# A change to a kernel

A Trainium2 kernel in Tile. Each change is traced through the code before it is run; then its result is given, and at the end why.

## The inputs

From the reference program:

~~~python
D_MODEL = 1024
BATCH = 1
SEQ = 256
DEPTH = 2
D_MIX = 1024
M_HEADS = 4
M_HEAD_DIM = 96
M_WIDTH = M_HEADS * M_HEAD_DIM
M_CHUNK = 128
CONV_WIDTH = 4
A_HEADS = 6
A_NOPE = 64
A_ROPE = 32
A_QK_DIM = A_NOPE + A_ROPE
A_V_DIM = 64
A_WIDTH = A_HEADS * A_V_DIM
A_Q_RANK = 256
A_KV_RANK = 128
ROPE_THETA = 10000.0
Q_BLOCK = 128
C_GROUPS = 4
C_GROUP_DIM = 64
C_WIDTH = C_GROUPS * C_GROUP_DIM
C_CHUNK = 128
IN_SIZES = (M_WIDTH, M_WIDTH, M_WIDTH, M_WIDTH, M_HEADS, M_HEADS,
            A_Q_RANK, A_KV_RANK, A_ROPE, C_WIDTH, C_WIDTH)
D_IN = 4 * M_WIDTH + 2 * M_HEADS + A_Q_RANK + A_KV_RANK + A_ROPE + 2 * C_WIDTH
N_GROUPS = 4
EXPERTS_PER_GROUP = 8
N_EXPERTS = N_GROUPS * EXPERTS_PER_GROUP
TOP_K = 2
D_EXPERT = 256
MOE_BLOCK = 256
EPS = 1e-6
DEPTH_2 = 1
HEAD_DIM = 64
N_HEADS_MOBA = 8
N_HEADS_SB = 8
WIDTH_MOBA = N_HEADS_MOBA * HEAD_DIM
WIDTH_SB = N_HEADS_SB * HEAD_DIM
MOBA_BLOCK = 256
MOBA_TOPK = 3
MOBA_Q_CHUNK = 16
SB_Q_BLOCK = 128
REL_BUCKETS = 32
def setup_inputs(seed=0):
    out = dict(first_inputs(seed))
    for name, value in second_inputs(seed + 1).items():
        if name != "x":
            out[name + "_2"] = value
    return out
def setup_inputs(seed=0):
    import zlib
    import numpy as np
    out = dict(_drawn_inputs(seed))
    spreads = {}
    factors = {'m_conv_b': 3.403,
     'a_q_norm': 4.251,
     'a_q_head_norm': 4.554,
     'a_k_head_norm': 3.703,
     'c_v_norm': 8.0,
     'mix_out_norm': 3.014,
     'ffn_norm': 2.776,
     'b_group': 7.808,
     'b_expert': 4.423,
     'norm_w_2': 8.0,
     'merge_gate_b_2': 41.656,
     'q_norm_w_2': 8.0,
     'k_norm_w_2': 8.0,
     'rel_bias_2': 5.98}
    for name, (base, spread) in spreads.items():
        noise = np.random.default_rng([zlib.crc32(name.encode()), seed]).standard_normal(out[name].shape)
        drawn = base * np.exp(spread * noise) if base else spread * noise
        out[name] = jnp.asarray(drawn.astype(out[name].dtype))
    for name, factor in factors.items():
        out[name] = (out[name] * factor).astype(out[name].dtype)
    return out
~~~

## The kernel

This version passes the check below. Parts that the changes do not touch are left out, as marked.

~~~python
import math
from contextlib import ExitStack
import numpy as np
import concourse.bass as bass
import concourse.tile as tile
from concourse import mybir
from concourse._compat import with_exitstack
F32 = mybir.dt.float32
F32R = mybir.dt.float32r
BF = mybir.dt.bfloat16
I32 = mybir.dt.int32
AF = mybir.ActivationFunctionType
OP = mybir.AluOpType
AX = mybir.AxisListType.X
PSUM = bass.MemoryType.PSUM
L = 2
D = 1024
NEG = -1e30
EPS = 1e-6
NE = 32
SLOTS = 64
LATE = 6
N8 = dict(w=5, hi=2, lo=2, h=2, a=6, b=3, y=1, x=1)
N2 = dict(a=2, b=3, c=5)
NPS = dict(acc=4, a=2, b=2)
EARLY = (6, 8, 10)
W_IN_CHUNKS = (256, 256, 256, 256, 200, 192, 192, 96, 256, 256, 256)
W_IN_OFF = [0]
for _c in W_IN_CHUNKS:
    W_IN_OFF.append(W_IN_OFF[-1] + _c)
VC = dict(attn=0, ffn=8, mix=16, conv_w=24, conv_b=56, gate=64, aq=66, akv=68, qh=69, kh=70, bs=71)
NVC = 75
RC = dict(qr=0, kr=32, cv=64, bias=320)
NRC = 356
ORDER2 = (0, 1, 2, 3, 4, 5, 8, 9, 10, 11, 12, 13, 6, 7, 14, 15, 16, 17, 18, 19, 20, 21, 22, 23)
CC = {}
_o = 0
for _n, _w in (("ident", 128), ("le", 128), ("iota", 64), ("desc8", 8), ("desc4", 4), ("neg_gt", 128),
               ("neg_lt", 128), ("neg_ge", 128), ("lt", 128), ("tri", 128), ("bucket", 384), ("freq", 16)):
    CC[_n] = (_o, _o + _w)
    _o += _w
NCC = _o
NKEEP = CC["neg_gt"][0]
V2 = dict(norm=0, gb=8, qn=24, kn=25, rel=26)
NV2 = 34
INV_FREQ = None
def consts_array():
    c = np.zeros((128, NCC), np.float32)
    def put(n, a):
        lo, hi = CC[n]
        c[:a.shape[0], lo:hi] = a
    p = np.arange(128)[:, None]
    f = np.arange(128)[None, :]
    put("ident", (p == f).astype(np.float32))
    put("neg_gt", np.where(p > f, NEG, 0).astype(np.float32))
    put("neg_lt", np.where(p < f, NEG, 0).astype(np.float32))
    put("neg_ge", np.where(p >= f, NEG, 0).astype(np.float32))
    put("le", (p <= f).astype(np.float32))
    put("lt", (p < f).astype(np.float32))
    put("tri", np.where(p >= f, -1, 0).astype(np.float32))
    m = np.arange(384)
    dist = 255 - m
    n = np.maximum(dist, 0)
    nf = np.maximum(n, 1).astype(np.float64)
    large = np.minimum(16 + (np.log(nf / 16) / math.log(8) * 16).astype(np.int64), 31)
    bucket = np.where(n < 16, n, large)
    oh = np.zeros((33, 384), np.float32)
# ... lines 68 to 75 left out
    put("freq", np.broadcast_to(inv, (128, 16)))
    return c
@with_exitstack
def block_kernel(ctx: ExitStack, tc: tile.TileContext, A, out, dbg=None):
    nc = tc.nc
    cp = ctx.enter_context(tc.tile_pool(name="consts", bufs=1))
    bp = ctx.enter_context(tc.tile_pool(name="big", bufs=1))
    sp = ctx.enter_context(tc.tile_pool(name="small", bufs=2))
    pp = ctx.enter_context(tc.tile_pool(name="psum", bufs=4, space=PSUM))
    dp = ctx.enter_context(tc.tile_pool(name="dram", bufs=1, space=bass.MemoryType.DRAM))
    def shaped(v, shape):
        if len(shape) == 3:
            return v.rearrange("p (a b) -> p a b", a=shape[1])
        if len(shape) == 4:
            return v.rearrange("p (a b c) -> p a b c", a=shape[1], b=shape[2])
        return v
    def big(tag, shape, dt=F32, name="b8"):
        n = int(np.prod(shape[1:]))
        assert n <= 2048
        t = bp.tile([128, 2048], dt, name=name, tag=f"b8_{tag}", bufs=N8[tag])
        return shaped(t[:, :n], shape)
    def bigs(tag, *shapes):
        t = bp.tile([128, 2048], F32, name="b8", tag=f"b8_{tag}", bufs=N8[tag])
        o, r = 0, []
        for sh in shapes:
            n = int(np.prod(sh[1:]))
            r.append(shaped(t[:, o:o + n], sh))
            o += n
        assert o <= 2048
        return r
    def mid(tag, shape, dt=F32, name="m2"):
        n = int(np.prod(shape[1:]))
        assert n <= 512
        t = bp.tile([128, 512], dt, name=name, tag=f"m2_{tag}", bufs=N2[tag])
        return shaped(t[:, :n], shape)
    shared = dict(o1="kr", o2="krs", rest="ka_", t8="kb_", slot="krr", wg="cos_qr", lg="sin_qr", lb="cos_kr", ab="sin_kr")
    def small(shape, dt=F32, name="t", bufs=1):
        return sp.tile(shape, dt, name=name, tag=shared.get(name, name), bufs=bufs)
    def mm(tag):
        return pp.tile([128, 512], F32, name="mm", tag=f"ps_{tag}", bufs=NPS[tag])
    def acc():
        return mm("acc")
    queue, loaded, nxt, lent = [], {}, [0], [False]
    free = ["w"] * N8["w"]
    def late(key, tag):
        return tag in ("x", "hi", "lo") and key[2] >= NE - LATE
    def pump():
        while nxt[0] < len(queue):
            key, ap = queue[nxt[0]]
            fit = [t for t in free if t == "w" or key[0] == "e" and not late(key, t)]
            if not fit:
                break
            tag = max(fit, key=lambda t: t != "w")
            free.remove(tag)
            t = bp.tile([128, 2048], F32, name="w", tag=f"b8_{tag}", bufs=N8[tag])
            nc.sync.dma_start(t[:, :ap.shape[1]], ap)
            loaded[key] = t[:, :ap.shape[1]], tag
            nxt[0] += 1
    def reclaim():
        free[:] = [t for t in free if t == "w"]
        lent[0] = False
    def lend(tag, n):
        lent[0] = True
        free.extend([tag] * n)
        pump()
    def take(key):
        return loaded[key][0]
    def done(*keys):
        for k in keys:
            t = loaded.pop(k)[1]
            if t == "w" or lent[0]:
                free.append(t)
        pump()
    def following(l):
        if l < L:
            return ("in", l, 0), A["w_in"][l][:, :8 * W_IN_OFF[1]]
        return ("in2", ORDER2[0]), A["w_in_2"][ORDER2[0]]
    for l in range(L):
        ex = []
        for i in range(NE // 2 + 1):
            for c in range(2):
                ex.extend((("e", l, e, c), A["w_e"][l, e, c]) for e in range(2 * i, min(2 * i + 2, NE)))
            ex.extend((("e", l, e, 2), A["w_e"][l, e, 2]) for e in range(max(2 * i - 2, 0), 2 * i))
        for i in range(len(W_IN_CHUNKS)):
            a, b = W_IN_OFF[i], W_IN_OFF[i + 1]
            if l == 0 or i:
                queue.append((("in", l, i), A["w_in"][l][:, 8 * a:8 * b]))
            if i == 1:
                queue.append((("u", l), A["w_u"][l]))
            if i in EARLY:
                queue.append(ex.pop(0))
        queue.extend((("out", l, i), A["w_out"][l][:, i * 2048:(i + 1) * 2048]) for i in range(4))
        ex.insert(len(ex) - 4, following(l + 1))
        queue.extend(ex)
    for i in ORDER2[1:]:
        queue.append((("in2", i), A["w_in_2"][i]))
    for n in ("w_up_a", "w_up_b"):
        for i in range(2):
            queue.append(((n, i), A[n][i]))
    for i in range(4):
        queue.append((("out2", i), A["w_out_2"][i]))
    split_keys = [k for k, _ in queue if k[0] not in "eu"]
    def split(w):
        n = w.shape[1]
        hi = big("hi", [128, n], F32R, name="whi")
        lo = big("lo", [128, n], F32R, name="wlo")
        for s_ in (slice(0, n // 2), slice(n // 2, n)):
            nc.scalar.activation(hi[:, s_], w[:, s_], AF.Copy)
            nc.vector.tensor_sub(lo[:, s_], w[:, s_], hi[:, s_].bitcast(F32))
        return hi, lo
    def bc(ap, axis, n):
        sh = list(ap.shape)
        sh.insert(axis, n)
        return ap.unsqueeze(axis).to_broadcast(sh)
    eng_i = [0]
    def copy(o, i):
        eng_i[0] ^= 1
        if eng_i[0]:
            nc.scalar.activation(o, i, AF.Copy)
        else:
            nc.vector.tensor_copy(o, i)
    def copy_scaled(o, i, s):
        eng_i[0] ^= 1
        if eng_i[0]:
            nc.scalar.activation(o, i, AF.Identity, bias=0.0, scale=s)
        else:
            nc.vector.tensor_scalar(o, i, s, None, op0=OP.mult)
    tap_n = [0]
    def tap(name, ap):
        if dbg is not None and name in dbg:
            nc.sync.dma_start(dbg[name], ap)
    def load_row(l):
        t = small([128, NRC], name="row", bufs=1)
        (nc.scalar if l else nc.sync).dma_start(t, A["row"][l:l + 1, :].to_broadcast([128, NRC]))
        row.append(t)
    C = cp.tile([128, NKEEP], F32, name="C")
    nc.scalar.dma_start(C[:, :128], A["consts"][:, :128])
    x = big("x", [128, 2, D], name="x")
    for j in range(2):
        nc.sync.dma_start(x[:, j], A["x"][j * 128:(j + 1) * 128])
    vec = [cp.tile([128, NVC], F32, name=f"vec{l}") for l in range(L)]
    nc.scalar.dma_start(vec[0], A["vec"][0])
    C0 = big("b", [128, NCC - NKEEP], name="C0")
    pos_i = cp.tile([128, 2], I32, name="pos_i")
    pump()
    v2 = cp.tile([128, NV2], F32, name="v2")
# ... lines 222 to 228 left out
    def cc(n):
        a, b = CC[n]
        return C[:, a:b] if b <= NKEEP else C0[:, a - NKEEP:b - NKEEP]
    ident = cc("ident")
    bfc = {n: cp.tile([128, 128], BF, name=f"bf_{n}") for n in ("ident", "neg_gt", "neg_lt", "neg_ge", "lt")}
    ones = cp.tile([128, 1], F32, name="ones")
    nc.vector.memset(ones, 1.0)
    nident = cp.tile([128, 4], F32, name="nident")
    nc.vector.tensor_scalar(nident[96:100], ident[96:100, 96:100], -1.0, None, op0=OP.mult)
    ones_bf = cp.tile([128, 1], BF, name="ones_bf")
    nc.vector.memset(ones_bf, 1.0)
    def rsqrt(v):
        n = v.shape[1]
        y, t = small([128, 24], name="rs_y", bufs=2)[:, :n], small([128, 24], name="rs_t", bufs=2)[:, :n]
        nc.vector.tensor_scalar(y.bitcast(I32), v.bitcast(I32), -0.5, 1597463007.0, op0=OP.mult, op1=OP.add)
        for i in range(3):
            nc.vector.scalar_tensor_tensor(t, y, -0.5, y, op0=OP.mult, op1=OP.mult)
            nc.vector.tensor_mul(t, t, v)
            nc.vector.scalar_tensor_tensor(v if i == 2 else y, t, 1.5, y, op0=OP.add, op1=OP.mult)
    def rsq(v, scale=1.0, eps=EPS):
        nc.vector.tensor_scalar(v, v, scale, eps, op0=OP.mult, op1=OP.add)
        rsqrt(v)
    dwide = dp.tile([128, 8, 384], F32, name="dwide")
    def bias_lines():
        relx = cp.tile([33, 8], F32, name="relx")
        nc.vector.tensor_copy(relx[:32], v2[:32, V2["rel"]:V2["rel"] + 8])
        nc.vector.memset(relx[32:33], 1.0)
        ps = mm("b")
        nc.tensor.matmul(ps[:8, :384], relx, cc("bucket")[:33], start=True, stop=True)
        line = mid("b", [128, 384], name="line")[:8]
        nc.vector.tensor_copy(line, ps[:8, :384])
        dline = dp.tile([8, 384], F32, name="dline")
        nc.scalar.dma_start(dline, line)
        nc.scalar.dma_start(dwide, bass.AP(tensor=dline.tensor, offset=dline.offset, ap=[[0, 128], [384, 8], [1, 384]]))
    sinT = cp.tile([128, 2, 16], F32, name="sinT")
    cosT = cp.tile([128, 2, 16], F32, name="cosT")
    def rope_tables():
        posf = cp.tile([128, 2], F32, name="posf")
# ... lines 267 to 271 left out
        BIG = 1.5 * 2.0 ** 23
# ... lines 273 to 284 left out
    def warm(n):
        ps = mm("b")
        for _ in range(n):
            nc.tensor.matmul(ps, ones_bf.to_broadcast([128, 128]), ones_bf.to_broadcast([128, 512]), start=True, stop=True)
    def add_x(po, scale=None):
        for n in range(2):
            for j in range(2):
                xa = x[:, j, n * 512:(n + 1) * 512]
                if scale is None:
                    nc.vector.tensor_add(xa, xa, po[j][n])
                else:
                    nc.vector.scalar_tensor_tensor(xa, po[j][n], scale, xa, op0=OP.mult, op1=OP.add)
    def square(s4, j, n):
        junk = mid("a", [128, 512], name="junk")
        nc.scalar.activation(junk, x[:, j, n * 512:(n + 1) * 512], AF.Square, scale=1.0 / 32,
                             accum_out=s4[:, j, n:n + 1])
    def norm(s4):
        r = small([128, 2], name="rx", bufs=2)
        nc.vector.scalar_tensor_tensor(r, s4[:, :, 0], EPS, s4[:, :, 1], op0=OP.add, op1=OP.add)
        rsqrt(r)
        return r
    def norm_stats():
        s4 = small([128, 2, 2], name="ss4")
        for n in range(2):
            for j in range(2):
                square(s4, j, n)
        return norm(s4)
    def across(r):
        ps = mm("b")
        for j in range(2):
            nc.tensor.matmul(ps[:, j * 128:(j + 1) * 128], r[:, j:j + 1].to_broadcast([128, 128]), ident, start=True,
                             stop=True)
        rb = small([128, 256], name="rb", bufs=1)
        nc.vector.tensor_copy(rb, ps[:, :256])
        return rb
    def transpose_x(gain):
        hT, lT = big("h", [128, 8, 256], F32R, name="hT"), big("h", [128, 8, 256], F32R, name="lT")
        for k2 in range(4):
            ps = mm("ab"[k2 % 2]).rearrange("p (a b) -> p a b", a=2)
            for a in range(2):
                k = 2 * k2 + a
                for j in range(2):
                    nc.tensor.transpose(ps[:, a, j * 128:(j + 1) * 128], x[:, j, k * 128:(k + 1) * 128], ident)
                hilo(hT[:, k], lT[:, k], ps[:, a], gain[:, k:k + 1])
        return hT, lT
    def hilo(h, l, src, scale):
        nc.scalar.activation(h, src, AF.Identity, bias=0.0, scale=scale)
        nc.vector.scalar_tensor_tensor(l, src, scale, h.bitcast(F32), op0=OP.mult, op1=OP.subtract)
    def mm3(ps, st, mv, first, last):
        nc.tensor.matmul(ps, st[0], mv[0], start=first, stop=False)
        nc.tensor.matmul(ps, st[0], mv[1], start=False, stop=False)
        nc.tensor.matmul(ps, st[1], mv[0], start=False, stop=last)
    def chan(ps, hT, w, c0, n, na=2, K=8):
        for k in range(K):
            for a in range(na):
                mm3(ps[:n, a], [t[:, k, c0 + a * n:c0 + (a + 1) * n] for t in w], [t[:, k] for t in hT],
                    k == 0 and a == 0, k == K - 1 and a == na - 1)
    def tokm(ps, hT, w, n, K=8):
        for k in range(K):
            for j in range(2):
                mm3(ps[:, j], [t[:, k, j * 128:(j + 1) * 128] for t in hT], [t[:, k, :n] for t in w],
                    k == 0 and j == 0, k == K - 1 and j == 1)
    ready = {}
    def prepare(key):
        if key not in ready:
            ready[key] = split(take(key))
            done(key)
    def chunks(key, k):
        prepare(key)
        i = split_keys.index(key) + 1
        if i < len(split_keys) and split_keys[i] in loaded and split_keys[i][:2] == key[:2]:
            prepare(split_keys[i])
        return [t.rearrange("p (k c) -> p k c", k=k) for t in ready.pop(key)]
    def mixer(l):
        if l:
            load_row(l)
        V, R = vec[l], row[l]
        def vc(n, w=1, lo=0, hi=128):
            return V[lo:hi, VC[n]:VC[n] + w]
        def win(i):
            return chunks(("in", l, i), 8)
# ... lines 366 to 390 left out
        w0 = win(0)
        pq = acc().rearrange("p (a b) -> p a b", a=2)
        chan(pq, hT, w0, 0, 128)
        cg, sq = bigs("a", [128, 3, 256], [128, 3, 256])
# ... lines 395 to 397 left out
        w1 = win(1)
        pk = acc().rearrange("p (a b) -> p a b", a=2)
        chan(pk, hT, w1, 0, 128)
        nc.scalar.activation(cg[:, 2], pk[:, 0], AF.Identity, bias=0.0, scale=vc("akv"))
# ... lines 402 to 498 left out
        for h3 in range(2):
            hs = range(3 * h3, 3 * h3 + 3)
            P = big("a", [128, 3, 384], name="P")
# ... lines 502 to 524 left out
            PT = big("a", [128, 3, 384], name="PT")
# ... lines 526 to 532 left out
        for j in range(2):
            ps = mm("a")[:, :384].rearrange("p (a b) -> p a b", a=6)
            for h in range(6):
                PT = PTs[h // 3][:, h % 3]
# ... lines 537 to 554 left out
        for i in range(2):
            w = win(2 + i)
            ps = acc().rearrange("p (a b) -> p a b", a=2)
            tokm(ps, hT, w, 256)
            xs = mid("c", [128, 2, 256], name="gx")
# ... lines 560 to 591 left out
        for ci, tiles in ((4, ((1, 100), (5, 100))), (5, ((4, 96), (2, 96))), (6, ((6, 96), (3, 96))),
                          (7, ((7, 96),))):
            w = win(ci)
            ps = acc().rearrange("p (a b) -> p a b", a=2)
            chan(ps, hT, w, 0, tiles[0][1], len(tiles))
            for a, (t, n) in enumerate(tiles):
                nc.vector.tensor_mul(cx[:n, t], ps[:n, a], rb[:n])
        G = slice(96, 100)
# ... lines 600 to 664 left out
        for i in range(3):
            w = win(8 + i)
            ps = acc().rearrange("p (a b) -> p a b", a=2)
            tokm(ps, hT, w, 256)
            nv = 192 if i < 2 else 0
            for j in range(2):
                if nv:
# ... lines 672 to 705 left out
        lend("a", N8["a"] - 1)
        po = [[acc() for n in range(2)] for j in range(2)]
        r_ = Router(l)
        lend("b", N8["b"] - 2)
        def product(i, j, n):
            mm3(po[j][n], [t[:, order[i], j * 128:(j + 1) * 128] for t in (yh, yl)],
                [t[:, i % 2, n * 512:(n + 1) * 512] for t in wo], i == 0, i == 7)
        for i, k in enumerate(order):
# ... lines 714 to 724 left out
        for j in range(2):
            for n in range(2):
                for i in (6, 7):
                    product(i, j, n)
                s_ = slice(n * 512, (n + 1) * 512)
                nc.vector.tensor_add(x[:, j, s_], x[:, j, s_], po[j][n])
                r_.tokens(j, n)
        tap(f"x_mix{l}", x)
        return r_.route()
    class Router:
        def __init__(self, l):
            self.l = l
            self.rw = mid("c", [128, 8, 36], name="rw")
            nc.scalar.dma_start(self.rw, A["w_r"][l].rearrange("p (k c) -> p k c", k=8))
            g = vec[l][:, VC["ffn"]:VC["ffn"] + 8]
            nc.vector.tensor_mul(self.rw, self.rw, bc(g, 2, 36))
            self.xT = big("a", [128, 8, 256], name="xT")
            self.xh = big("b", [128, 2, D], F32R, name="xh")
            self.xl = big("b", [128, 2, D], F32R, name="xl")
            self.s4 = small([128, 2, 2], name="ss4")
        def tokens(self, j, n):
# ... lines 746 to 753 left out
            if n:
                nc.scalar.activation(xT, ps, AF.Copy)
            else:
                nc.vector.tensor_copy(xT, ps)
            if n:
                for k in range(8):
                    nc.tensor.matmul(self.pl[:, j * 36:(j + 1) * 36], self.xT[:, k, j * 128:(j + 1) * 128], self.rw[:, k],
                                     start=k == 0, stop=k == 7)
            xh, xl = (t[:, j, n * 512:(n + 1) * 512] for t in (self.xh, self.xl))
            nc.scalar.activation(xh, xa, AF.Copy)
            nc.vector.tensor_sub(xl, xa, xh.bitcast(F32))
        def route(self):
            l, xh, xl, pt = self.l, self.xh, self.xl, self.pl
            R = row[l]
            warm(22)
# ... lines 769 to 783 left out
            def first(dst, vals, m, desc, lead):
# ... lines 785 to 790 left out
                for j in range(2):
                    nc.vector.tensor_mul(dst[:, j], dst[:, j], bc(desc, 1, 4) if lead == 3 else desc)
                yield
                nc.vector.tensor_reduce(m, dst, AX, OP.max)
# ... lines 795 to 797 left out
            def experts_of_groups():
                yield from first(o1, e0, m8, desc8, 3)
                nc.vector.scalar_tensor_tensor(rest.rearrange("p j g i -> p j (g i)"), o1.rearrange("p j g i -> p j (g i)"),
                                               -3e38, lb[:, :, 4:36], op0=OP.mult, op1=OP.add)
                yield
                yield from first(o2, rest, m8, desc8, 3)
# ... lines 804 to 821 left out
            nc.tensor.matmul(pr[:, 64:96], ones_bf.to_broadcast([128, 128]), ab[:, 1], start=False, stop=True)
            slot = t1([128, 2, 32], "slot")
            nc.vector.scalar_tensor_tensor(slot, pr[:, :64].rearrange("p (j e) -> p j e", j=2), 1.0, ab,
                                           op0=OP.add, op1=OP.mult)
            mc, mci = t1([128, 1], "mc"), t1([1, 1], "mci", I32)
            nc.vector.tensor_reduce(mc, pr[:, 64:96], AX, OP.max)
            nc.vector.tensor_copy(mci, mc[0:1])
            gm, gs, gp, m12, cf = (t1([128, 2], n) for n in ("gm", "gs", "gp", "m12", "cf"))
            gex, s12 = t1([128, 2, 4], "gex"), t1([128, 2, 2], "s12")
            nc.vector.tensor_reduce(gm, lg[:, :, 0:4], AX, OP.max)
            nc.vector.tensor_sub(gex, lg[:, :, 0:4], bc(gm, 2, 4))
            nc.scalar.activation(gex, gex, AF.Exp)
            nc.vector.tensor_reduce(gs, gex, AX, OP.add)
            nc.vector.tensor_mul(gex, gex, ohg)
            nc.vector.tensor_reduce(gp, gex, AX, OP.add)
            for i, t in enumerate((a1, a2)):
                t8 = small([128, 2, 32], name="t8", bufs=1)
                nc.vector.tensor_mul(t8, t, lg[:, :, 4:36])
                nc.vector.tensor_reduce(s12[:, :, i], t8, AX, OP.add)
            nc.vector.tensor_reduce(m12, s12, AX, OP.max)
            nc.vector.tensor_sub(s12, s12, bc(m12, 2, 2))
            nc.scalar.activation(s12, s12, AF.Exp)
            nc.vector.tensor_reduce(cf, s12, AX, OP.add)
            nc.vector.tensor_mul(cf, cf, gs)
            nc.vector.reciprocal(cf, cf)
            nc.vector.tensor_mul(cf, cf, gp)
            nc.vector.tensor_mul(s12, s12, bc(cf, 2, 2))
            nc.vector.tensor_mul(s12, s12, bc(r2, 2, 2))
            wg = t1([128, 2, 32], "wg")
            for j in range(2):
                nc.vector.tensor_scalar(wg[:, j], a1[:, j], s12[:, j, 0:1], None, op0=OP.mult)
                nc.vector.scalar_tensor_tensor(wg[:, j], a2[:, j], s12[:, j, 1:2], wg[:, j], op0=OP.mult, op1=OP.add)
            whl = t1([128, 2, NE // 2, 6], "whl", F32R)
            rb_ = bc(rh, 2, NE // 2)
            nc.gpsimd.tensor_copy(whl[:, :, :, 4], rb_)
            nc.gpsimd.tensor_tensor(whl[:, :, :, 5], rb_, whl[:, :, :, 4].bitcast(F32), op=OP.subtract)
            for j in range(2):
                w2 = wg[:, j].rearrange("p (i e) -> p i e", e=2)
                nc.vector.tensor_copy(whl[:, j, :, 0:4:2], w2)
                nc.vector.tensor_sub(whl[:, j, :, 1:4:2], w2, whl[:, j, :, 0:4:2].bitcast(F32))
            most = nc.values_load(mci[0:1, 0:1], min_val=0, max_val=256)
            lend("hi", N8["hi"])
            lend("lo", N8["lo"])
            lend("x", 1)
            return xh, xl, whl, slot, most
    def experts(l, xh, xl, whl, slot):
        nonlocal x
        g = vec[l][:, VC["ffn"]:VC["ffn"] + 8]
        po = [[acc() for n in range(2)] for j in range(2)]
        Ps, gts, hs = {}, {}, {}
        X = big("h", [128, 8, 256], name="X")
        yhl = big("h", [128, 2, 2, 512], F32R, name="yhl")
        def onehot(q):
            P = Ps[q] = mid("c", [128, 2, 256], F32R, name="P")
            for j in range(2):
                nc.vector.tensor_tensor(P[:, j].rearrange("p (e s) -> p e s", e=4), bc(cc("iota"), 1, 4),
                                        bc(slot[:, j, 4 * q:4 * q + 4], 2, SLOTS), op=OP.is_equal)
        def gates(q):
            P = Ps[q]
            pg = mm("a")
            for p in range(2):
                for j in range(2):
                    nc.tensor.matmul(pg[:, 6 * p:6 * p + 6], P[:, j, p * 128:(p + 1) * 128], whl[:, j, 2 * q + p],
                                     start=j == 0, stop=j == 1)
            gs4 = small([128, 2, 3, 2], name="gs4", bufs=2)
            nc.vector.tensor_copy(gs4, pg[:, :12].rearrange("p (q e i) -> p q e i", q=2, e=3))
            gt = gts[q] = small([128, 2, 2], name="gt2", bufs=2)
            for a in range(2):
                s_ = slice(64 * a, 64 * a + 64)
                v = gs4[s_, :, a:3:2 - a]
                nc.vector.tensor_tensor(gt[s_], v[:, :, :, 0], v[:, :, :, 1], op=OP.add)
        def gather(q, k2s=range(4)):
            P = Ps[q]
            for k2 in k2s:
                ps = mm("a").rearrange("p (a b) -> p a b", a=2)
                for a in range(2):
                    k = 2 * k2 + a
                    i = 0
                    for t in (xh, xl):
                        for j in range(2):
                            nc.tensor.matmul(ps[:, a], t[:, j, k * 128:(k + 1) * 128], P[:, j], start=i == 0,
                                             stop=i == 3)
                            i += 1
                    copy_scaled(X[:, k], ps[:, a], g[:, k:k + 1])
        def keys(i):
            return [[("e", l, 2 * i + a, c) for c in range(3)] for a in range(2)]
        def hidden(i, mid_way):
            q, p = divmod(i, 2)
            kk_ = keys(i)
            ph = mm("b")
            for k in range(8):
                for a in range(2):
                    nc.tensor.matmul(ph[64 * a:64 * a + 64], X[:, k, (2 * p + a) * 64:(2 * p + a + 1) * 64],
                                     take(kk_[a][k // 4])[:, (k % 4) * 512:(k % 4 + 1) * 512], start=k == 0, stop=k == 7)
                if k == 3:
                    done(kk_[0][0], kk_[1][0])
                    mid_way()
            done(kk_[0][1], kk_[1][1])
            th = mid("a", [128, 256], name="eth")
            nc.scalar.activation(th, ph[:, :256], AF.Tanh, scale=gts[q][:, p, 1:2])
            h = hs[i] = mid("b", [128, 256], name="eh")
            nc.vector.scalar_tensor_tensor(h, th, 1.0, ph[:, :256], op0=OP.add, op1=OP.mult)
            nc.vector.scalar_tensor_tensor(h, h, gts[q][:, p, 0:1], ph[:, 256:], op0=OP.mult, op1=OP.mult)
        def turn(i):
            q, p = divmod(i, 2)
            h = hs[i]
            pT = mm("a")
            for c in range(2):
                nc.tensor.transpose(pT[:, c * 128:(c + 1) * 128], h[:, c * 128:(c + 1) * 128], ident)
            for j in range(2):
                nc.tensor.transpose(pT[:, 256 + j * 128:256 + (j + 1) * 128],
                                    Ps[q][:, j, p * 128:(p + 1) * 128].bitcast(F32), ident)
            hT = mid("b", [128, 256], name="ehT")
            nc.scalar.activation(hT, pT[:, :256], AF.Copy)
            PT = mid("c", [128, 256], F32R, name="ePT")
            nc.scalar.activation(PT, pT[:, 256:], AF.Copy)
            hs[i] = hT, PT
        def outp(i, between):
            hT, PT = hs[i]
            kk_ = keys(i)
            for n in range(2):
                py = mm("ab"[n])
                for c in range(2):
                    for a in range(2):
                        nc.tensor.matmul(py[64 * a:64 * a + 64], hT[:, c * 128 + 64 * a:c * 128 + 64 * a + 64],
                                         take(kk_[a][2])[:, c * 1024 + n * 512:c * 1024 + (n + 1) * 512],
                                         start=c == 0, stop=c == 1)
                nc.scalar.activation(yhl[:, n, 0], py, AF.Copy)
                nc.vector.tensor_sub(yhl[:, n, 1], py, yhl[:, n, 0].bitcast(F32))
                between(n)
            done(kk_[0][2], kk_[1][2])
            combine(i, 0)
        def combine(i, n):
            PT = hs[i][1]
            for t in range(2):
                for j in range(2):
                    nc.tensor.matmul(po[j][n], PT[:, j * 128:(j + 1) * 128], yhl[:, n, t],
                                     start=i == 0 and t == 0, stop=i == 15 and t == 1)
        def prepare_four(q, n):
            gather(q, (2 * n, 2 * n + 1))
            if n:
                gates(q)
        onehot(0)
        prepare_four(0, 0)
        prepare_four(0, 1)
        for i in range(16):
            q, p = divmod(i, 2)
            if i == 14:
                x = big("x", [128, 2, D], name="x")
                for j in range(2):
                    nc.vector.tensor_add(x[:, j], xh[:, j].bitcast(F32), xl[:, j].bitcast(F32))
            def mid_way():
                if i > 1:
                    combine(i - 2, 1)
                if i:
                    turn(i - 1)
            hidden(i, mid_way)
            if i == 15:
                reclaim()
                prepare(following(l + 1)[0])
            if p == 0 and q < 7:
                onehot(q + 1)
            if i:
                outp(i - 1, (lambda n: prepare_four(q + 1, n)) if p and q < 7 else lambda n: None)
        combine(14, 1)
        turn(15)
        outp(15, lambda n: None)
        combine(15, 1)
        add_x(po)
    def overflow(l, xh, xl, whl, slot, most):
        g = vec[l][:, VC["ffn"]:VC["ffn"] + 8]
        with tc.If(most > SLOTS):
            pk = mid("c", [128, NE, 6], name="pk")
            nc.vector.tensor_copy(pk[:, :, 0:2], slot.rearrange("p j e -> p e j"))
            for i in range(2):
                nc.vector.tensor_copy(pk.rearrange("p (i e) c -> p i e c", e=2)[:, :, :, 2 + 2 * i:4 + 2 * i],
                                      whl[:, i, :, 0:4].rearrange("p i (e c) -> p i e c", e=2).bitcast(F32))
            per = dp.tile([NE, 128, 6], F32, name=f"per{l}")
            nc.sync.dma_start(per.rearrange("e p c -> p e c"), pk)
            with tc.For_i(0, NE, 1) as e:
                c6 = small([128, 6], name="c6", bufs=1)
                nc.sync.dma_start(c6, per[bass.ds(e, 1)].rearrange("e p c -> p (e c)"))
                wc = []
                for c in range(3):
                    t = big("a", [128, 2048], name="wx")
                    nc.sync.dma_start(t, A["w_e"][l, bass.ds(e, 1), c].rearrange("e p n -> p (e n)"))
                    wc.append(t)
                wr = small([128, 2, 4], F32R, name="c6r", bufs=1)
                nc.vector.tensor_copy(wr[:, :, 0:2], c6[:, 2:6].rearrange("p (j i) -> p j i", j=2))
                nc.vector.tensor_copy(wr[:, :, 2:4], whl[:, :, 0, 4:6].bitcast(F32))
                for _ in range(1, 256 // SLOTS):
                    nc.vector.tensor_scalar(c6[:, 0:2], c6[:, 0:2], -float(SLOTS), None, op0=OP.add)
                    P = mid("c", [128, 2, SLOTS], F32R, name="Px")
                    for j in range(2):
                        nc.vector.tensor_scalar(P[:, j], cc("iota"), c6[:, j:j + 1], None, op0=OP.is_equal)
                    pg = mm("a")
                    for j in range(2):
                        nc.tensor.matmul(pg[:SLOTS, 0:4], P[:, j], wr[:, j], start=j == 0, stop=j == 1)
                    gt = small([128, 6], name="gtx", bufs=1)[:SLOTS]
                    nc.vector.tensor_copy(gt[:, 0:4], pg[:SLOTS, 0:4])
                    nc.vector.tensor_add(gt[:, 4:6], gt[:, 0:4:2], gt[:, 1:4:2])
                    X = mid("b", [128, 8, SLOTS], name="Xx")
                    ps = shaped(mm("a"), [128, 8, SLOTS])
                    for k in range(8):
                        for i in range(4):
                            nc.tensor.matmul(ps[:, k], (xh, xl)[i // 2][:, i % 2, k * 128:(k + 1) * 128], P[:, i % 2],
                                             start=i == 0, stop=i == 3)
                    for k in range(8):
                        copy_scaled(X[:, k], ps[:, k], g[:, k:k + 1])
                    ph = mm("b")[:SLOTS]
                    for k in range(8):
                        nc.tensor.matmul(ph, X[:, k], wc[k // 4][:, (k % 4) * 512:(k % 4 + 1) * 512], start=k == 0,
                                         stop=k == 7)
                    h = mid("a", [128, 512], name="hx")[:SLOTS]
                    nc.scalar.activation(h[:, 256:], ph[:, :256], AF.Tanh, scale=gt[:, 5:6])
                    nc.vector.scalar_tensor_tensor(h[:, :256], h[:, 256:], 1.0, ph[:, :256], op0=OP.add, op1=OP.mult)
                    nc.vector.scalar_tensor_tensor(h[:, :256], h[:, :256], gt[:, 4:5], ph[:, 256:], op0=OP.mult,
                                                   op1=OP.mult)
                    pT = mm("a")
                    for c in range(2):
                        nc.tensor.transpose(pT[:, c * SLOTS:(c + 1) * SLOTS], h[:, c * 128:(c + 1) * 128],
                                            ident[:SLOTS, :SLOTS])
                        nc.tensor.transpose(pT[:SLOTS, 128 + c * 128:256 + c * 128], P[:, c].bitcast(F32), ident)
                    hT = mid("b", [128, 2 * SLOTS], name="hTx")
                    nc.scalar.activation(hT, pT[:, :2 * SLOTS], AF.Copy)
                    PT = mid("c", [128, 256], F32R, name="PTx")[:SLOTS]
                    nc.scalar.activation(PT, pT[:SLOTS, 128:384], AF.Copy)
                    yhl = big("y", [128, 2, 1024], F32R, name="yx")[:SLOTS]
                    for n in range(2):
                        py = mm("b")[:SLOTS]
                        for c in range(2):
                            nc.tensor.matmul(py, hT[:, c * SLOTS:(c + 1) * SLOTS],
                                             wc[2][:, c * 1024 + n * 512:c * 1024 + (n + 1) * 512], start=c == 0,
                                             stop=c == 1)
                        s_ = slice(n * 512, (n + 1) * 512)
                        nc.scalar.activation(yhl[:, 0, s_], py, AF.Copy)
                        nc.vector.tensor_sub(yhl[:, 1, s_], py, yhl[:, 0, s_].bitcast(F32))
                        for j in range(2):
                            po = acc()
                            for t in range(2):
                                nc.tensor.matmul(po, PT[:, j * 128:(j + 1) * 128], yhl[:, t, s_], start=t == 0,
                                                 stop=t == 1)
                            xa = x[:, j, s_]
                            nc.vector.tensor_add(xa, xa, po)
    def moe(l, xh, xl, whl, slot, most):
        experts(l, xh, xl, whl, slot)
        overflow(l, xh, xl, whl, slot, most)
        tap(f"x_moe{l}", x)
    def second():
        gain = v2[:, 0:8]
        hT = transpose_x(gain)
        r = norm_stats()
        rb = across(r)
        rb2 = bc(rb, 1, 2)
        bias = big("b", [128, 8, 256], name="bias")
        nc.scalar.dma_start(bias, bass.AP(tensor=dwide.tensor, offset=dwide.offset + 127,
                                          ap=[[8 * 384 - 1, 128], [384, 8], [1, 256]]))
        def win2(i):
            return chunks(("in2", i), 8)
        qs = small([128, 2], name="qs", bufs=1)
        nc.vector.tensor_scalar(qs[:, 0:1], v2[:, V2["qn"]:V2["qn"] + 1], 0.125, None, op0=OP.mult)
        nc.vector.tensor_copy(qs[:, 1:2], v2[:, V2["kn"]:V2["kn"] + 1])
        def tok512(i, dst):
            for c in range(2):
                w = win2(i + c)
                ps = acc().rearrange("p (a b) -> p a b", a=2)
                tokm(ps, hT, w, 256)
                for j in range(2):
                    copy_scaled(dst[:, j, c * 256:(c + 1) * 256], ps[:, j], r[:, j:j + 1])
        def normed(i, which):
            o = qk[:, which]
            t, sq_ = bigs("a", [128, 2, 512], [128, 2, 512])
            tok512(i, t)
            t16 = t.rearrange("p j (h c) -> p (j h) c", h=8)
            nc.scalar.activation(sq_, t, AF.Square)
            rn = small([128, 16], name="rn", bufs=2)
            nc.vector.tensor_reduce(rn, sq_.rearrange("p j (h c) -> p (j h) c", h=8), AX, OP.add)
            rsq(rn, 1.0 / 64)
            nc.vector.tensor_mul(t16, t16, bc(rn, 2, 64))
            for c2 in range(2):
                ps = mm("a").rearrange("p (a b) -> p a b", a=2)
                for a in range(2):
                    for j in range(2):
                        c = 2 * c2 + a
                        nc.tensor.transpose(ps[:, a, j * 128:(j + 1) * 128], t[:, j, c * 128:(c + 1) * 128], ident)
                copy_scaled(o[:, 2 * c2:2 * c2 + 2], ps, qs[:, which:which + 1])
            return o
        masks = mid("c", [128, 3, 128], name="masks")
        lo_, hi_ = CC["lt"][0], CC["tri"][1]
        nc.scalar.dma_start(masks[:, 0:2], A["consts"][:, lo_:hi_].rearrange("p (a b) -> p a b", a=2))
        nc.vector.memset(masks[:, 2], -1.0)
        lt, tri, negones = (masks[:, i] for i in range(3))
        def plain(i, dst, scale=1.0):
            for c in range(2):
                w = win2(i + c)
                ps = acc().rearrange("p (a b) -> p a b", a=2)
                chan(ps, hT, w, 0, 128)
                nc.vector.scalar_tensor_tensor(dst[:, 2 * c:2 * c + 2], ps, scale, rb2, op0=OP.mult, op1=OP.mult)
# ... lines 1120 to 1125 left out
        for h2 in range(4):
            po = mm("a")
            for a in range(2):
                h = 2 * h2 + a
# ... lines 1130 to 1133 left out
                S = mid("c", [128, 384], name="S2")
# ... lines 1135 to 1149 left out
                PT = mid("b", [128, 384], name="PT2")
                copy(PT, pt[:, :384])
                nc.tensor.matmul(po[pr, 0:256], va[:, 0, h * 64:(h + 1) * 64], PT[:, 0:256], start=True, stop=False)
                nc.tensor.matmul(po[pr, 128:256], va[:, 1, h * 64:(h + 1) * 64], PT[:, 256:384], start=False,
                                 stop=True)
            copy(oa[:, h2], po[:, :256])
        tap("oa", oa)
        qb, kb = bigs("b", [128, 4, 256], [128, 4, 256])
# ... lines 1158 to 1178 left out
        for h2 in range(4):
            po = mm("b")
            for a in range(2):
                h = 2 * h2 + a
# ... lines 1183 to 1193 left out
                nc.scalar.activation(wt, pe[:, :384], AF.Exp)
                nc.tensor.matmul(po[pr, 0:256], vb[:, 0, h * 64:(h + 1) * 64], wt[:, 0:256], start=True, stop=False)
                nc.tensor.matmul(po[pr, 128:256], vb[:, 1, h * 64:(h + 1) * 64], wt[:, 256:384], start=False,
                                 stop=True)
            copy(ob[:, h2], po[:, :256])
        tap("ob", ob)
        def silu_gate(i, o):
            ohl = big("b", [128, 2, 1024], F32R, name="ohl")
            oh, ol = (ohl[:, t].rearrange("p (c t) -> p c t", c=4) for t in range(2))
            for c in range(2):
                w = win2(i + c)
                ps = acc().rearrange("p (a b) -> p a b", a=2)
                chan(ps, hT, w, 0, 128)
                t = mid("a", [128, 2, 256], name="gt")
# ... lines 1208 to 1221 left out
        for c in range(8):
            w = win2(16 + c)
            ps = acc().rearrange("p (a b) -> p a b", a=2)
            chan(ps, hT, w, 0, 128)
            gt_ = gl[c // 4][:, 2 * (c % 4):2 * (c % 4) + 2]
# ... lines 1227 to 1231 left out
        for br, (o, name) in enumerate(((oa, "w_up_a"), (ob, "w_up_b"))):
            for half in range(2):
                w = chunks((name, half), 4)
                for c in range(2):
                    s_ = slice(4 * half + 2 * c, 4 * half + 2 * c + 2)
                    pu = acc().rearrange("p (a b) -> p a b", a=2)
                    chan(pu, o, w, 256 * c, 128, K=4)
                    t = gl[br][:, s_]
                    if br == 0:
                        nc.vector.scalar_tensor_tensor(yT[:, s_], t, 1.0, pu, op0=OP.add, op1=OP.mult)
                    else:
                        nc.vector.scalar_tensor_tensor(t, t, 1.0, pu, op0=OP.add, op1=OP.mult)
                        nc.vector.tensor_add(yT[:, s_], yT[:, s_], t)
                        nc.scalar.activation(yh[:, s_], yT[:, s_], AF.Copy)
                        nc.vector.tensor_sub(yl[:, s_], yT[:, s_], yh[:, s_].bitcast(F32))
        po = [[acc() for n in range(2)] for j in range(2)]
        for i in range(4):
            w = chunks(("out2", i), 2)
            def product(a, j, n):
                k = 2 * i + a
                mm3(po[j][n], [t[:, k, j * 128:(j + 1) * 128] for t in (yh, yl)],
                    [t[:, a, n * 512:(n + 1) * 512] for t in w], k == 0, k == 7)
            if i < 3:
# ... lines 1255 to 1258 left out
        for n in range(2):
            for j in range(2):
                for a in range(2):
                    product(a, j, n)
                xa = x[:, j, n * 512:(n + 1) * 512]
                nc.vector.scalar_tensor_tensor(xa, po[j][n], 0.5, xa, op0=OP.mult, op1=OP.add)
                nc.sync.dma_start(out[j * 128:(j + 1) * 128, n * 512:(n + 1) * 512], xa)
    for l in range(L):
        moe(l, *mixer(l))
    second()
def pack(I):
    f = lambda a: np.asarray(a)
    c = np.ascontiguousarray
    A = {"consts": consts_array()}
    A["x"] = c(f(I["x"])[0])
    A["pos"] = c(f(I["positions"])[0])
    def kp(w):
        return w.reshape(-1, 128, w.shape[1]).transpose(1, 0, 2)
# ... lines 1277 to 1284 left out
    cols = np.concatenate([ar[cq], ar[ckv], q[0], ar[kr], ar[cu], ar[cv], q[1], ar[mi], k[1], ar[mf], k[0], q[2],
                           k[2], q[3], k[3],
                           v[:192], o[:64], v[192:], o[64:128], o[128:]])
    assert sorted(cols) == list(range(2472)) and W_IN_OFF[-1] == 2472
    W = np.empty((L, 128, 8 * 2472), np.float32)
    for l in range(L):
        wl = kp(w_in[l][:, cols])
        for i in range(len(W_IN_CHUNKS)):
            a, b = W_IN_OFF[i], W_IN_OFF[i + 1]
            W[l][:, 8 * a:8 * b] = wl[:, :, a:b].reshape(128, -1)
# ... lines 1295 to 1302 left out
    w1, w3, w2 = f(I["w1"]), f(I["w3"]), f(I["w2"])
    We = np.empty((L, NE, 3, 128, 2048), np.float32)
    v = We[:, :, :2].reshape(L, NE, 2, 128, 4, 2, 256)
    for i, w in enumerate((w1, w3)):
        v[:, :, :, :, :, i] = w.reshape(L, NE, 2, 4, 128, 256).transpose(0, 1, 2, 4, 3, 5)
    We[:, :, :2] = v.reshape(L, NE, 2, 128, 2048)
    We[:, :, 2] = w2.reshape(L, NE, 2, 128, 1024).transpose(0, 1, 3, 2, 4).reshape(L, NE, 128, 2048)
    A["w_e"] = We
    vec = np.zeros((L, 128, NVC), np.float32)
    row = np.zeros((L, NRC), np.float32)
    for l in range(L):
        def put(n, a, lo=0):
            vec[l][lo:lo + a.shape[0], VC[n]:VC[n] + a.shape[1]] = a
        put("attn", f(I["attn_norm"])[l].reshape(8, 128).T)
        put("ffn", f(I["ffn_norm"])[l].reshape(8, 128).T)
# ... lines 1318 to 1333 left out
    v2[:, V2["qn"]] = np.tile(f(I["q_norm_w_2"])[0], 2)
    v2[:, V2["kn"]] = np.tile(f(I["k_norm_w_2"])[0], 2)
# ... lines 1336 to 1342 left out
def kernel(**inputs):
# ... lines 1344 to 1348 left out
    A = {n[3:]: nc.dram_tensor(n, a.shape, mybir.dt.from_np(a.dtype), kind="ExternalInput").ap()
         for n, a in arrays.items()}
    out = nc.dram_tensor("out", (256, D), F32, kind="ExternalOutput").ap()
# ... lines 1352 to 1356 left out
~~~

## The check

Each version is built for the chip and then run in the instruction-level simulator with its race detector on. The run must end, and the outputs must be finite and agree with the reference within bounds. A version can fail by a data race, a semaphore race, a deadlock, NaN or inf, wrong values, a read of memory that it has not written, or a refusal by the build. The simulator fills memory that was never written with NaN and refuses most reads of bytes that still belong to an earlier tile. Tile gives a tile its slot at its first write; tiles of one tag take their slots in the order in which the code first writes them, while other ready work may be reordered; a deadlock over slots is found when the kernel is built.

## Change 1, to the kernel above

~~~diff
--- before.py
+++ after.py
@@ -19,7 +19,7 @@
 EPS = 1e-6
 NE = 32
 SLOTS = 64
-LATE = 6
+LATE = 8
 N8 = dict(w=5, hi=2, lo=2, h=2, a=6, b=3, y=1, x=1)
 N2 = dict(a=2, b=3, c=5)
 NPS = dict(acc=4, a=2, b=2)
@@ -118,7 +118,7 @@
     queue, loaded, nxt, lent = [], {}, [0], [False]
     free = ["w"] * N8["w"]
     def late(key, tag):
-        return tag in ("x", "hi", "lo") and key[2] >= NE - LATE
+        return key[2] >= NE - (LATE if tag in ("x", "hi", "lo") else 2 if tag in "ay" and key[3] == 2 else 0)
     def pump():
         while nxt[0] < len(queue):
             key, ap = queue[nxt[0]]
@@ -165,7 +165,7 @@
             if i in EARLY:
                 queue.append(ex.pop(0))
         queue.extend((("out", l, i), A["w_out"][l][:, i * 2048:(i + 1) * 2048]) for i in range(4))
-        ex.insert(len(ex) - 4, following(l + 1))
+        ex.insert(len(ex) - 8, following(l + 1))
         queue.extend(ex)
     for i in ORDER2[1:]:
         queue.append((("in2", i), A["w_in_2"][i]))
@@ -864,7 +864,7 @@
             lend("lo", N8["lo"])
             lend("x", 1)
             return xh, xl, whl, slot, most
-    def experts(l, xh, xl, whl, slot):
+    def experts(l, xh, xl, whl, slot, most):
         nonlocal x
         g = vec[l][:, VC["ffn"]:VC["ffn"] + 8]
         po = [[acc() for n in range(2)] for j in range(2)]
@@ -975,14 +975,15 @@
                     combine(i - 2, 1)
                 if i:
                     turn(i - 1)
+                if i == 15:
+                    prepare(following(l + 1)[0])
             hidden(i, mid_way)
-            if i == 15:
-                reclaim()
-                prepare(following(l + 1)[0])
             if p == 0 and q < 7:
                 onehot(q + 1)
             if i:
                 outp(i - 1, (lambda n: prepare_four(q + 1, n)) if p and q < 7 else lambda n: None)
+        reclaim()
+        overflow(l, xh, xl, whl, slot, most)
         combine(14, 1)
         turn(15)
         outp(15, lambda n: None)
@@ -1057,15 +1058,14 @@
                         nc.scalar.activation(yhl[:, 0, s_], py, AF.Copy)
                         nc.vector.tensor_sub(yhl[:, 1, s_], py, yhl[:, 0, s_].bitcast(F32))
                         for j in range(2):
-                            po = acc()
+                            po = mm("b")
                             for t in range(2):
                                 nc.tensor.matmul(po, PT[:, j * 128:(j + 1) * 128], yhl[:, t, s_], start=t == 0,
                                                  stop=t == 1)
                             xa = x[:, j, s_]
                             nc.vector.tensor_add(xa, xa, po)
     def moe(l, xh, xl, whl, slot, most):
-        experts(l, xh, xl, whl, slot)
-        overflow(l, xh, xl, whl, slot, most)
+        experts(l, xh, xl, whl, slot, most)
         tap(f"x_moe{l}", x)
     def second():
         gain = v2[:, 0:8]
~~~

### Trace

1. Hunks in order.
- `LATE` 6 to 8: experts 24..31 no longer go to lent `b8_x`, `b8_hi`, `b8_lo` slots.
- `late`: also bars chunk 2 of experts 30, 31 from tags a and y. `pump` calls it only after `key[0] == "e"`, so `key[3]` exists.
- `ex.insert(len(ex) - 8, ...)`: the next stage's first weight moves 4 places earlier in the queue; tag w.
- `experts` takes `most`.
- `prepare(following(l + 1)[0])` moves into `mid_way` at i = 15; writes `b8_hi`, `b8_lo`.
- `reclaim()` and `overflow` move ahead of `combine(14, 1)`, `turn(15)`, `outp(15)`, `combine(15, 1)`, `add_x(po)`. The `tc.If` now sits among live tiles.
- The overflow `po` moves from `ps_acc` to `ps_b`.

2. Queue tail. The last 8 entries of `ex`: e30c0, e31c0, e30c1, e31c1, e28c2, e29c2, e30c2, e31c2. `following` now sits just before e30c0. `hidden(15)` takes e30c0 at k = 0, so `following` is already in `loaded` when `mid_way` runs at k = 3. It is a non-"e" key, so it needs a w slot at the queue head.

3. Does `pump` reach it in time? The list holds at least 5 w plus lent 5 a, 1 b, 2 hi, 2 lo, 1 x. From expert 24 on hi, lo and x do not fit: at least 11 slots remain. At the start of `hidden(15)`, `outp(13)` is done, so everything before `following` is released (e26c2, e27c2 by `outp(13)`, e28/e29 c0, c1 by `hidden(14)`). All w slots not holding later keys are free, and later keys load only after `following`. It loads, and the 8 remaining entries fit in the other slots, at least 10, with e30c2 and e31c2 restricted to w or b. Neither is taken before `outp(15)`; `prepare` releases a w slot through `done(key)`, and any w slot freed by `hidden(15)` or `outp(14)` also qualifies. `pump` prefers non-w tags, so e30c0..e28c2 take the a and b slots and w stays open for them. No missing key shows.

4. `split` at i = 15. `whi`, `wlo` take slots of the 2-slot tags `b8_hi`, `b8_lo`. The last lent hi/lo contents are experts up to 23; e22c2, e23c2 are read in `outp(11)` at i = 12, well before i = 15. The new `x` at i = 14 likewise follows its last borrower. `whi`, `wlo` stay live across the `If`, which allocates neither tag.

5. Slots needed inside the `If`. The block is scheduled as one unit: nothing written after it can run before it ends, so a tile read after it keeps its slot throughout. Live across it, per tag:
- `ps_acc`: four `po`, all 4 slots. The overflow no longer calls `acc()`, so this need is gone.
- `ps_a`, `ps_b`: `ph` of i = 15 is read only inside `hidden`; `py` ends in `outp(14)`. Both free.
- `m2_b` (3): `hs[15]` = `eh`, read by `turn(15)`. `ehT` of 14 ends in `outp(14)`. Inside: `Xx`, `hTx`. 1 + 2 = 3 fits.
- `m2_a` (2): `eth` finished; `hx` needs 1.
- `b8_a` (6): three `wx` at once. After `outp(14)` the only expert weights still to be read are e30c2, e31c2, which `late` keeps out of a. `xT` is router-only in the printed lines. Room for three.
- `b8_y`: only `yx`.
- `m2_c` (5): counted in the next step.

6. `m2_c`. Live across the `If`: `Ps[7]`, read by `turn(15)` through `Ps[q][:, j, p * 128:...]`, and `ePT` of 14, read by `combine(14, 1)`. Inside: `pk` (finished after its DMA to `per`), then `Px` and `PTx` per round. `turn(14)` ran in `mid_way` at i = 15. Write order of the tag near the end: `onehot(7)` at i = 12 writes `Ps[7]`; then `ePT` of 12 (i = 13), of 13 (i = 14), of 14 (i = 15), then `pk`, `Px`, `PTx`, and two more `Px`, `PTx` pairs (`range(1, 4)` is 3 rounds). Slots come from a free pool: 2 held, 3 free. `pk`, `Px`, `PTx` take 3. Round 2: `Px` needs a slot; `pk`'s last reader is the DMA before the `For_i`, and round 1's `Px` is last read by the transposes of round 1, inside the body. Even if `pk` is held to the end of the block, round 2's `Px` follows round 1's `Px` release, and its `PTx` follows round 1's `PTx` release after the `po` matmuls. No cycle forms. The margin is zero to one slot.

7. `ps_b` inside the overflow, 2 slots. Per round: `ph`, then n = 0: `py`, `po` j = 0, `po` j = 1; n = 1 the same. `ph` is released after the second `scalar_tensor_tensor`. `py` is released after `tensor_sub(yhl[:, 1, s_], py, ...)`, which `po`'s t = 1 matmul needs anyway. `po` j = 0 takes the slot `ph` left; `po` j = 1 takes `py`'s after that `tensor_sub`, which depends on no `po`. n = 1: `py` waits on `tensor_add(xa, xa, po)` of j = 0, whose matmuls are earlier on TensorE. Each `po` group opens with `start=t == 0` over all 128 partitions and 512 columns of its own bank, so stale bits from the 64-partition `py` are cleared.

8. The open groups in `ps_acc`. `po[j][n]` started at i = 0 and continue after the `If` with `start` false. The Trainium skill, "PSUM — Partial Sum Buffer", states that a first matmul clears bits only in its own bank; the overflow's starts land in `ps_a` and `ps_b` tiles, other banks, so the sums continue.

9. Values. `x` is rebuilt at i = 14 from `xh + xl`, before the overflow adds into it. `nonlocal x` rebinding makes `overflow` see that tile. `add_x(po)` now adds after the overflow instead of before: only the order of summation changes. The overflow reads `xh`, `xl`, `whl`, `slot`, none rewritten. Its `yx` is tag y, apart from `yhl` in `b8_h`, whose n = 1 half of step 14 waits for `combine(14, 1)` before `outp(15)` overwrites it, the same order as in code. `gts[7]` is finished by `hidden(15)`.

10. `reclaim` now comes after `outp(14)`. Between, `done` returns a and b tags to `free`, but the queue head after e31c2 is non-"e" and fits only w. After `reclaim`, `done(e30c2, e31c2)` frees w only. DMAs pumped before the `If` go into w slots whose readers are all before it, since `done` follows those reads in code. The w count is preserved: `reclaim` keeps w entries and w tiles always return. Parts of `route` and `tokens` are left out and are not assumed.

11. Weighing. No fault is found that is certain. The riskiest points are the slots held across the `If`: `m2_b` at exactly 3 of 3, and `m2_c` with two held. They are closed by `N2 = dict(a=2, b=3, c=5)`, by `po = mm("b")` removing the fifth `ps_acc` need, and by the new `late` clause for `b8_a`. A build-time slot deadlock is the main remaining risk; the version is expected to pass.

Verdict before the run: it passes the check (chance of passing: 70 in 100).

### Result

The version deadlocked.

~~~text
DeadlockException: Deadlock detected!
Tile pk_3249 (needed by I-3248, BassTileConditionalBlock from kernel.py::994) is waiting for a slot of tag 'm2_c' of pool 'big' (bufs=5); only 1 of that tag's slots is held (by P_2983), but this control-flow block can't start until as many are free as its body uses.
Tile whi_3777 (needed by I-3779, InstActivation from kernel.py::183) is waiting for a slot of tag 'b8_hi' of pool 'big' (bufs=2); all of that tag's slots are held by whi_3207, whi_3716.
Tile w_3610 (needed by I-3611, InstDMACopy from kernel.py::131) is waiting for a slot of tag 'b8_w' of pool 'big' (bufs=5); all of that tag's slots are held by w_3135, w_3158, w_3213, w_3242, w_3608.
Tile w_5252 (needed by I-5253, InstDMACopy from kernel.py::131) is waiting for a slot of tag 'b8_x' of pool 'big' (bufs=1); all of that tag's slots are held by x_3123.
If the tiles on a line above must be live at the same time, raise bufs= for their tag or give some of them another tag.
  line 1352, in kernel: with _tile.TileContext(nc) as tc:
~~~

## Trying a fix

The block at I-3248 needs as many free `m2_c` slots as its body uses, while `P_2983` holds one of five. The body names `pk` once and, over the three rounds of `range(1, 256 // SLOTS)`, `Px` and `PTx` three times each: seven tiles, so it can use all five slots. `P_2983` is `Ps[7]`, read by `turn(15)`, which the change put behind `overflow`; its `pT` must follow the body's `ps_a` tiles. The `b8_hi`, `b8_w` and `b8_x` lines concern later work. `m2_b` has the same slip: six `Xx` and `hTx` tiles over three slots, with `eh` of 15 held. A repair can cap the body at three and two. Allocating these four once per expert does that and keeps the early overflow.

~~~diff
--- before.py
+++ after.py
@@ -1011,7 +1011,10 @@
                 nc.vector.tensor_copy(wr[:, :, 0:2], c6[:, 2:6].rearrange("p (j i) -> p j i", j=2))
                 nc.vector.tensor_copy(wr[:, :, 2:4], whl[:, :, 0, 4:6].bitcast(F32))
+                P = mid("c", [128, 2, SLOTS], F32R, name="Px")
+                X = mid("b", [128, 8, SLOTS], name="Xx")
+                hT = mid("b", [128, 2 * SLOTS], name="hTx")
+                PT = mid("c", [128, 256], F32R, name="PTx")[:SLOTS]
                 for _ in range(1, 256 // SLOTS):
                     nc.vector.tensor_scalar(c6[:, 0:2], c6[:, 0:2], -float(SLOTS), None, op0=OP.add)
-                    P = mid("c", [128, 2, SLOTS], F32R, name="Px")
                     for j in range(2):
                         nc.vector.tensor_scalar(P[:, j], cc("iota"), c6[:, j:j + 1], None, op0=OP.is_equal)
@@ -1022,5 +1025,4 @@
                     nc.vector.tensor_copy(gt[:, 0:4], pg[:SLOTS, 0:4])
                     nc.vector.tensor_add(gt[:, 4:6], gt[:, 0:4:2], gt[:, 1:4:2])
-                    X = mid("b", [128, 8, SLOTS], name="Xx")
                     ps = shaped(mm("a"), [128, 8, SLOTS])
                     for k in range(8):
@@ -1044,7 +1046,5 @@
                                             ident[:SLOTS, :SLOTS])
                         nc.tensor.transpose(pT[:SLOTS, 128 + c * 128:256 + c * 128], P[:, c].bitcast(F32), ident)
-                    hT = mid("b", [128, 2 * SLOTS], name="hTx")
                     nc.scalar.activation(hT, pT[:, :2 * SLOTS], AF.Copy)
-                    PT = mid("c", [128, 256], F32R, name="PTx")[:SLOTS]
                     nc.scalar.activation(PT, pT[:SLOTS, 128:384], AF.Copy)
                     yhl = big("y", [128, 2, 1024], F32R, name="yx")[:SLOTS]
~~~

The body now names three `m2_c` tiles and two `m2_b` tiles. With `Ps[7]` and `ePT` of 14 held, `m2_c` comes to five of five; with `eh` of 15 held, `m2_b` comes to three of three. Rewriting one tile in each round adds waits on its earlier readers, which Tile tracks. The remaining risk is another tag that the first message hid, such as `b8_a` with three `wx`, or a fault of the open `po` groups across the block. Chance of passing: 77 in 100.

The patched version passed the check.

The run confirms that capping the body's tiles in `m2_c` and `m2_b` removes the deadlock; it was not run on a chip. The patch cures the fault and keeps the early overflow. It adds waits between rounds, since each round now rewrites the same four tiles. The `m2_b` hunks were not tested alone, so their need is unproven. The cap of three in `m2_c` is also tighter than the message asks: it shows only `P_2983` held there, so the "five of five" of the try is an upper bound and a body of four such tiles would likely fit. Calling `overflow` after `combine(15, 1)` would likely also mend it, at the cost of that early placement.

## Why change 1 failed

The rule comes from the message: the block's whole demand on a tag must be free at entry. That the demand grows with the tiles the body creates, up to `bufs`, is inferred: four free slots were refused to seven tiles, and with three tiles the build passed. Before the change `overflow` ran after `experts`, with `Ps[7]` and `ePT` finished, so no tile of the expert loop held a slot of this tag at entry.

On a chip. The build stops while the instructions are being ordered, so no program exists and nothing reaches a chip.

The trace in hindsight. Step 6 stood at the right tag, named `Ps[7]`, and closed wrongly: "2 held, 3 free. `pk`, `Px`, `PTx` take 3 ... No cycle forms." It assumed without checking that slots inside a `tc.If` are handed out tile by tile, so that only the peak live count matters. The kernel before the change had never exercised the need at entry with a slot of the tag held by the expert loop.

Step 5's "1 + 2 = 3 fits" for `m2_b` rests on the same assumption. That count describes the patched version, whose body names two such tiles, and not the failing one. Its "`hx` needs 1" for `m2_a` has the same slip: the body creates three `hx` tiles, so by the inferred count the block needs both slots, which are free once `eth` of 15 is finished.

Step 5's "nothing written after it can run before it ends" is likely false: the message shows one slot held, not two, so `combine(14, 1)` likely ran ahead of the block; `w_3608` and `whi_3716`, numbered after `pk_3249`, already hold slots as well. Step 11 inherited the slot counts.

Step 1 misreads one move, without effect on the verdict: `reclaim()` already stood ahead of `combine(14, 1)`, and the change puts it later, behind `outp(14)`, as step 10 says.

To carry over. When a control-flow block such as `tc.If` is moved, or a tile's last reader is put behind one, count every tile that its body creates per tag, unrolled rounds included, and check that this many slots (in this kernel, all of them where the count reaches `bufs`) can be free at entry. A tile of that tag whose last reader cannot run before the block deadlocks the build if it holds one of those slots. Allocating a tile once, outside the unrolled rounds, lowers the count.
